# Scheduling priority of the residual updates and the first-half norm statistics in the Strassen–Winograd down-projection of the FFN tail

A Trainium2 kernel in Tile, reviewed for correctness before it was run.

## The reference

~~~python
import math
import jax, jax.numpy as jnp
from jax import lax
import numpy as np
D_MODEL = 1024
BATCH = 1
SEQ = 512
DEPTH = 1
D_RNN = 1280
RNN_BLOCK = 64
N_RNN_BLOCKS = D_RNN // RNN_BLOCK
CONV_WIDTH = 4
LRU_C = 8.0
N_HEADS_MLA = 16
QK_NOPE = 64
QK_ROPE = 32
V_HEAD = 64
Q_LORA = 384
KV_LORA = 256
ROPE_THETA = 10000.0
Q_BLOCK = 128
D_FF = 2816
FFN_CONV = 3
EPS = 1e-6
D_IN = D_RNN + Q_LORA + KV_LORA + QK_ROPE + 2 * D_MODEL
kernel_name = "hybrid_rglru_mla_convffn_adaln"
def rmsnorm(x, g):
    xf = x.astype(jnp.float32)
    y = xf * lax.rsqrt(jnp.mean(xf * xf, axis=-1, keepdims=True) + EPS)
    return (y * g.astype(jnp.float32)).astype(x.dtype)
def causal_dwconv(x, w, b):
    K = w.shape[0]
    S = x.shape[1]
    xp = jnp.pad(x, ((0, 0), (K - 1, 0), (0, 0)))
    y = xp[:, 0:S] * w[0]
    for k in range(1, K):
        y = y + xp[:, k:k + S] * w[k]
    return y + b
def rotary(x, positions):
    half = QK_ROPE // 2
    inv_freq = ROPE_THETA ** (-jnp.arange(half, dtype=jnp.float32) / half)
    ang = positions.astype(jnp.float32)[..., None] * inv_freq
    ang = ang.reshape(ang.shape[:2] + (1,) * (x.ndim - 3) + (half,))
    cos, sin = jnp.cos(ang), jnp.sin(ang)
    xf = x.astype(jnp.float32)
    x1, x2 = xf[..., :half], xf[..., half:]
    out = jnp.concatenate([x1 * cos - x2 * sin, x2 * cos + x1 * sin], axis=-1)
    return out.astype(x.dtype)
def rg_lru(xc, positions, w_a, b_a, w_x, b_x, lru_param):
    B, S, W = xc.shape
    xb = xc.reshape(B, S, N_RNN_BLOCKS, RNN_BLOCK)
    r = jax.nn.sigmoid(jnp.einsum('bsnd,nde->bsne', xb, w_a).reshape(B, S, W) + b_a)
    i = jax.nn.sigmoid(jnp.einsum('bsnd,nde->bsne', xb, w_x).reshape(B, S, W) + b_x)
    log_a = -LRU_C * r.astype(jnp.float32) * jax.nn.softplus(-lru_param.astype(jnp.float32))
    a = jnp.exp(log_a)
    mult = jnp.sqrt(-jnp.expm1(2.0 * log_a))
    reset = (positions == 0)[..., None]
    a = jnp.where(reset, 0.0, a)
    mult = jnp.where(reset, 1.0, mult)
    bterm = mult * (i * xc).astype(jnp.float32)
    def combine(lhs, rhs):
        a1, b1 = lhs
        a2, b2 = rhs
        return a1 * a2, a2 * b1 + b2
    _, h = lax.associative_scan(combine, (a, bterm), axis=1)
    return h.astype(xc.dtype)
def causal_block_attention(q, k, v):
    B, S, H, Dk = q.shape
    Dv = v.shape[-1]
    nb = S // Q_BLOCK
    scale = 1.0 / math.sqrt(Dk)
    qb = q.reshape(B, nb, Q_BLOCK, H, Dk).transpose(1, 0, 2, 3, 4)
    kpos = jnp.arange(S)
    def one_block(args):
        qi, blk = args
        s = jnp.einsum('bqhd,bkhd->bhqk', qi, k).astype(jnp.float32) * scale
        qpos = blk * Q_BLOCK + jnp.arange(Q_BLOCK)
        mask = kpos[None, :] <= qpos[:, None]
        s = jnp.where(mask[None, None], s, -jnp.inf)
        p = jax.nn.softmax(s, axis=-1).astype(v.dtype)
        return jnp.einsum('bhqk,bkhd->bqhd', p, v)
    o = lax.map(one_block, (qb, jnp.arange(nb)))
    return o.transpose(1, 0, 2, 3, 4).reshape(B, S, H * Dv)
def setup_inputs(seed: int = 0) -> dict:
    key = jax.random.key(seed)
    ks = jax.random.split(key, 32)
    def nrm(k, shape, fan_in, mult=1.0):
        return jax.random.normal(k, shape, jnp.float32) * (mult * fan_in ** -0.5)
    def gain(k, shape):
        return 1.0 + 0.02 * jax.random.normal(k, shape, jnp.float32)
    def bias(k, shape):
        return 0.01 * jax.random.normal(k, shape, jnp.float32)
    L = DEPTH
    a0 = jax.random.uniform(ks[10], (L, D_RNN), jnp.float32, 0.9, 0.999)
    s0 = a0 ** (1.0 / LRU_C)
    lru_param = jnp.log(s0) - jnp.log1p(-s0)
    positions = (jnp.arange(SEQ, dtype=jnp.int32)[None, :]
                 + jax.random.randint(ks[31], (BATCH, 1), 0, SEQ, dtype=jnp.int32))
    return {
        "x": jax.random.normal(ks[0], (BATCH, SEQ, D_MODEL), jnp.float32),
        "c": jax.random.normal(ks[1], (BATCH, D_MODEL), jnp.float32),
        "positions": positions,
        "w_ada": nrm(ks[2], (L, D_MODEL, 6 * D_MODEL), D_MODEL, 0.5),
        "b_ada": bias(ks[3], (L, 6 * D_MODEL)),
        "norm1_g": gain(ks[4], (L, D_MODEL)),
        "w_in": nrm(ks[5], (L, D_MODEL, D_IN), D_MODEL),
        "conv_w": nrm(ks[6], (L, CONV_WIDTH, D_RNN), CONV_WIDTH),
        "conv_b": bias(ks[7], (L, D_RNN)),
        "w_gate_a": nrm(ks[8], (L, N_RNN_BLOCKS, RNN_BLOCK, RNN_BLOCK), RNN_BLOCK),
        "b_gate_a": bias(ks[9], (L, D_RNN)),
        "w_gate_x": nrm(ks[11], (L, N_RNN_BLOCKS, RNN_BLOCK, RNN_BLOCK), RNN_BLOCK),
        "b_gate_x": bias(ks[12], (L, D_RNN)),
        "lru_param": lru_param,
        "q_norm_g": gain(ks[13], (L, Q_LORA)),
        "w_uq": nrm(ks[14], (L, Q_LORA, N_HEADS_MLA * (QK_NOPE + QK_ROPE)), Q_LORA),
        "kv_norm_g": gain(ks[15], (L, KV_LORA)),
        "w_ukv": nrm(ks[16], (L, KV_LORA, N_HEADS_MLA * (QK_NOPE + V_HEAD)), KV_LORA),
        "w_proj_rnn": nrm(ks[17], (L, D_RNN, D_MODEL), D_RNN),
        "w_proj_mla": nrm(ks[18], (L, N_HEADS_MLA * V_HEAD, D_MODEL), N_HEADS_MLA * V_HEAD),
        "w_out": nrm(ks[19], (L, D_MODEL, D_MODEL), D_MODEL),
        "norm2_g": gain(ks[20], (L, D_MODEL)),
        "w_up": nrm(ks[21], (L, D_MODEL, 2 * D_FF), D_MODEL),
        "ffn_conv_w": nrm(ks[22], (L, FFN_CONV, 2 * D_FF), FFN_CONV),
        "ffn_conv_b": bias(ks[23], (L, 2 * D_FF)),
        "w_down": nrm(ks[24], (L, D_FF, D_MODEL), D_FF),
        "final_g": gain(ks[25], (D_MODEL,)),
    }
def reference(x, c, positions, w_ada, b_ada, norm1_g, w_in, conv_w, conv_b,
              w_gate_a, b_gate_a, w_gate_x, b_gate_x, lru_param, q_norm_g, w_uq,
              kv_norm_g, w_ukv, w_proj_rnn, w_proj_mla, w_out, norm2_g, w_up,
              ffn_conv_w, ffn_conv_b, w_down, final_g):
    B, S, D = x.shape
    H = N_HEADS_MLA
    c_act = jax.nn.silu(c)
    for l in range(DEPTH):
        mod = c_act @ w_ada[l] + b_ada[l]
        shift1, scale1, gate1, shift2, scale2, gate2 = [m[:, None, :] for m in jnp.split(mod, 6, axis=-1)]
        h = rmsnorm(x, norm1_g[l]) * (1.0 + scale1) + shift1
        proj = h @ w_in[l]
        o0 = D_RNN
        o1 = o0 + Q_LORA
        o2 = o1 + KV_LORA
        o3 = o2 + QK_ROPE
        o4 = o3 + D_MODEL
        x_rnn, q_lat, kv_lat, k_rope, g_rnn, g_mla = (
            proj[..., :o0], proj[..., o0:o1], proj[..., o1:o2],
            proj[..., o2:o3], proj[..., o3:o4], proj[..., o4:])
        xc = causal_dwconv(x_rnn, conv_w[l], conv_b[l])
        y_rnn = rg_lru(xc, positions, w_gate_a[l], b_gate_a[l], w_gate_x[l], b_gate_x[l], lru_param[l])
        q = (rmsnorm(q_lat, q_norm_g[l]) @ w_uq[l]).reshape(B, S, H, QK_NOPE + QK_ROPE)
        q_rope = rotary(q[..., QK_NOPE:], positions)
        q = jnp.concatenate([q[..., :QK_NOPE], q_rope], axis=-1)
        kv = (rmsnorm(kv_lat, kv_norm_g[l]) @ w_ukv[l]).reshape(B, S, H, QK_NOPE + V_HEAD)
        k_nope, v = kv[..., :QK_NOPE], kv[..., QK_NOPE:]
        k_r = jnp.broadcast_to(rotary(k_rope, positions)[:, :, None, :], (B, S, H, QK_ROPE))
        k = jnp.concatenate([k_nope, k_r], axis=-1)
        y_mla = causal_block_attention(q, k, v)
        merged = (jax.nn.sigmoid(g_rnn) * (y_rnn @ w_proj_rnn[l])
                  + jax.nn.sigmoid(g_mla) * (y_mla @ w_proj_mla[l]))
        x = x + gate1 * (merged @ w_out[l])
        h2 = rmsnorm(x, norm2_g[l]) * (1.0 + scale2) + shift2
        u = causal_dwconv(h2 @ w_up[l], ffn_conv_w[l], ffn_conv_b[l])
        u_gate, u_val = u[..., :D_FF], u[..., D_FF:]
        x = x + gate2 * ((jax.nn.silu(u_gate) * u_val) @ w_down[l])
    return rmsnorm(x, final_g)
_drawn_inputs = setup_inputs
def setup_inputs(seed=0):
    import zlib
    import numpy as np
    out = dict(_drawn_inputs(seed))
    spreads = {}
    factors = {'b_ada': 4.174,
     'norm1_g': 8.0,
     'conv_b': 7.509,
     'b_gate_a': 64.0,
     'b_gate_x': 60.9,
     'q_norm_g': 8.0,
     'w_uq': 2.799,
     'kv_norm_g': 8.0,
     'norm2_g': 8.0,
     'ffn_conv_b': 33.048,
     'final_g': 7.867}
    for name, (base, spread) in spreads.items():
        noise = np.random.default_rng([zlib.crc32(name.encode()), seed]).standard_normal(out[name].shape)
        drawn = base * np.exp(spread * noise) if base else spread * noise
        out[name] = __import__('jax').numpy.asarray(drawn.astype(out[name].dtype))
    for name, factor in factors.items():
        out[name] = (out[name] * factor).astype(out[name].dtype)
    return out
~~~

## The kernel before

This version gave wrong values:

~~~text
output 0 (1, 512, 1024): relative error 7.003e-01 (under 2e-2 is asked for); farthest at (0, 294, 654): -74.47742462158203 for 32.82236862182617
~~~

Parts that the change does not touch are left out, as marked.

~~~python
import math
from contextlib import ExitStack
import numpy as np
import concourse.bass as bass
import concourse.tile as tile
from concourse import mybir
from concourse.masks import make_identity
from concourse._compat import with_exitstack
F32 = mybir.dt.float32
F32R = mybir.dt.float32r
I32 = mybir.dt.int32
AF = mybir.ActivationFunctionType
ALU = mybir.AluOpType
ADD, SUB, MUL = ALU.add, ALU.subtract, ALU.mult
PSUM = bass.MemoryType.PSUM
P = 128
D = 1024
T = 512
NK = D // P
D_RNN = 1280
NR = D_RNN // P
QL = 384
KVL = 256
ROPE = 32
HEADS = 16
NOPE = 64
VH = 64
D_FF = 2816
NF = D_FF // P
EPS = 1e-6
LAT = QL + KVL + ROPE
_VCOLS = {}
_n = 0
for _name, _w in (("c", NK), ("n1", NK), ("b_sh1", NK), ("b_sc1", NK), ("qg", QL // P), ("kg", KVL // P),
                  ("n2", NK), ("b_sc2", NK), ("b_sh2", NK), ("cw", 4 * NR), ("cb", NR), ("ba", NR), ("bx", NR), ("lru", NR),
                  ("fw", 3 * 2 * NF), ("fb", 2 * NF)):
    _VCOLS[_name] = (_n, _w)
    _n += _w
NV = _n
NV0 = _VCOLS["n2"][0]
ZERO_AT = 200.0
LATB = 7
WAB = 8
CUT = 256
SQV = (1,)
AHD = 1000
AHH = 100
AHP = 100
AHA = 120
AHW = 40
POSK = 8
AHEAD = 100
LAG = 1
ORDL = False
AHC = 20
AHT = 50
ORD = True
ORDM = 3
ORDO = False
ORDE = False
AHL = 0
AHQ = 0
AHR = 50
AHM = 100
AHO = 0
WARM = 4
RAW = 3
BOOST = 100
LOW = 200
PRE = 8
QF = 2
PUTE = 'gpsimd'
FB = {0: 'tr', 1: 'tr', 2: 'acc', 12: 'acc', 14: 'fil'}
QB, KT = 5, 4
PT = 4
PB = {"tr": 3, "fil": 1, "gm": 1, "acc": 3}
FILLS = (1, 1, 1, 1, 1, 1, 1, 0, 0, 2, 2, 1, 1, 1, 0, 1)
ADA = (0, 1, 1, 0, 1, 1, 1, 1, 1, 2, 1, 1, 2, 3, 3, 2)
RFILL = (0, 0, 1, 1, 1, 1, 1, 1, 1, 0)
LASTK = 6
DPAIRS = 5
TTN = 1
AHE = 100
SQB = (1, 0, 2, 3)
EARLY = 4
STRASSEN = (5,7,9,11,13,15,17)
G2J = 18
ROOM = -1
QUEUES = {
    "PE": """
        0-8 b-c 9 d a e-u w-x 1h-1i v 10 13 y 1j 16 19 1c z 1k 11 14 12 15 22-25 17-18 1a-1b 1d-1g 1l 1o 1m 2n-2q 1n
        1p-21 26-27 29 38-3b 28 2a-2m 2r 3t-3w 2s-37 3c-3s 3x 40 43 46 49 3y-3z 41-42 44-45 47-48 4a-4b 4e-4g 4c-4d
        4h-4w 5j-5k 4x-5i 5l 7s-7t 5m-5r 7j-7q 7u-80 5s-66 7r 67-68 81-82 69-6v 83-89 6w-78 8m-8r 79-7c 91 94 9a 7d
        92-93 9b 95-99 9c ba 8s-90 bb-bd bj-bk be-bi bl 7e-7h 9d-9h 9l 9i-9k 9m 7i 9n-9y 8a-8h 9z-ab bm-bp ac-ae
        bq-bt 8i af-ao bu bw-bz cp cs cy bv 8j-8l c0 ct-cx c1-c3 cq-cr ap-ax cz-d0 ea ed-ei eb-ec ay-b1 ej-el b2
        c4-cc b3-b9 dj-do cd-cl d1-d5 d9 d6-d8 da cm-co dy dp-dr db-dc em-et dd-di ds-dt eu-ev du-dx fg fj fp-fq
        fk-fo fh-fi fr ew dz ex hp-hr e0 g2-gd hs-hx ey e1 ez e2 f0 e3 f1 e4 f2 e5 fs-fz f3 e6 ge-gp g0 gq-gt g1
        e7-e9 gy-h3 gu-gx hy-hz j4 j7 i0 f4 j8-jc j5-j6 f5 jd-jf h4-hc f6-f7 i1-i5 i9 i6-i8 ia f8-fd ib-id ij-ir
        jg-jj ie-ii fe-ff jk-jn kp ks ky-kz kt jo-jp ku-kx kq-kr l0 jq jy-jz jr-ju k0 hd k1 he k2 hf k3 hg-hi jv-jx
        hj-hm lj-ll hn-ho lm-lt k4-k5 ng-ni k6-kc l1 l5-l9 l2-l4 la nj-nr lb-lf lu m5-mg lg-li is-ix mh-ms iy-j1 lv
        lz m3 m0-m2 lw-ly n1-n6 m4 j2-j3 kd mt-mx p7-pa my-n0 pb-pf ke-kf n7-nf ns-nw o0 nx-nz o1 kg-km o2-o6 kn pg
        ko o7-o9 ph-pi r4 r7-rc r5-r6 oa-oi rd-rf oj-om q1-q6 pj pn-pr pk-pm ps on-ow pt ox pu-px q7-qa py-q0 qb-qf
        oy-p6 rg-rn sa sd-si sb-sc sj-sk sw ro-rp sl ua-ui rq-rx sx-t7 uj-ul qg-qj sm sq-st sn-sp t8-tb su-sv tc-tj
        qk-qt tk-tm ts-tu tn-to tv-tx tp-tr um uq-ut vg vj vp un-up vh-vi vk-vo uu-uv vq-vr qu-qv uw-v0 qw-r1 v1-v3
        r2-r3 wa wd wj-wk we-wi wb-wc wl vs-vz ry-s9 ty-u9 w0-w5 wm-wn w6 wo-wp v4 wq-wt w7-w9 v5-v7 wu-wv v8-v9
        ww-wx 104-107 wy-x3 va-vf x4-z4 108-109 z5-z8 10a-10v z9-zf 112-113 zg-zh 114-11d zi 10w 10z zj 110 10x-10y
        111 11e-11p zk-zp 11w-11x zq-zs 11y-127 zt-zz 128-129 100-103 11q 11t 12a-12c 11u 11r-11s 11v 12d-12j
        12q-12t 13e-13f 12u-12v 13g-13p 12w-12z 13q-13r 130-136 13s-141 12k-12p 137-13d 148-14h 14w-14x 14i-14n
        14y-157 142-147 158-159 14o-14s 15a-15j 14t-14v 15q-15v 16e-16f 15w-15x 16g-16p 15y-163 16q-16r 164-165
        16s-16z 15k 170-171 15n 166-167 15l-15m 15o-15p 168-16d 178-17v 172 175 17w 173-174 176-177 17x-18h 18q-18r
        18i-18j 18s-18y 19e-19f 18z-190 19g-19p 18k 18n 191-193 18l-18m 18o-18p 194 19q-19r 195 19s-1a1 196-19d
        1a8-1a9 1aw-1ax 1aa-1aj 1ay-1b7 1ak-1an 1a2 1a5 1b8-1b9 1ao 1a3-1a4 1a6 1ba-1bj 1a7 1ap-1av 1bq-1bv 1ce-1cf
        1bw-1bx 1cg-1cp 1by-1c1 1cq-1cr 1c2-1c5 1cs-1d1 1c6-1cd 1bk-1bm 1d8-1d9 1bn-1bp 1da-1dh 1d2 1d5 1di-1dl 1d6
        1d3-1d4 1d7 1dw 1dm-1dv 1dx-1ej 1eq-1et 1fk-1fl 1eu 1fm-1fv 1ek-1ep 1ev-1ez 1fw-1fx 1f0 1ge-1gf 1fy-1gd
        1gg-1ip 1f1 1iq 1f2 1ir 1f3 1is 1f4 1it 1f5 1iu 1f6 1iv 1f7-1fj 1iw-1jq 1kk-1kl 1jr-1kb 1kx 1kc-1kd 1ky
        1ke-1kg 1ko 1kh 1kp 1ki 1kq 1kj 1l0-1l2 1kr 1ku-1kw 1l6-1l8 1ks-1kt 1kz 1l9-1la 1l3-1l4 1li 1lc 1l5 1lb
        1ll-1lm 1lj-1lk 1lu-1lw 1ld-1le 1km-1kn 1lo-1lq 1lf-1lh 1ln 1lx-1ly 1m6-1m8 1mi-1mk 1m0 1mu 1m1-1m2 1lr
        1mv-1mw 1ls-1lt 1lz 1m9-1ma 1mc-1md 1n6 1me 1m3 1n7-1n8 1m4-1m5 1mb 1ml-1mm 1mo-1mq 1mf-1mh 1mn 1mx-1my
        1n0-1n2 1mr-1mt 1mz 1n9-1na 1n3-1n5 1nb 1o8-1oc 1nc-1nz 1od-1ou 1o0-1o7 1ov 1p4-1pr 1q0-1q2 1ow-1p3 1q3-1qn
        1ps 1pw-1py 1pt-1pv 1pz 1qo-1qv""",
    "DVE": """
        0-3 a 4 b 5-9 c-k o l-m p-q n u-w s r t 10-12 y x z 16 14 17-18 13 15 1c-1d 1a 1e 19 1b 1i 1g 1j 1f 1h 1o 1u
        1p 1v-1w 1k 1q 1x 1l 1y bs br 1z 1m 20 1s 21 1r 22 1t 1n 23 27-28 24-26 2d-2e 2g 2f 2i 2h 33-35 39 36-37
        2j-2m 38 2n-2p 29 2v-2y 3a-3c 2a 2z 31 3d 30 32 3e 2b 3f 2q av ax 2r aw 2s ay 2t-2u az-b1 2c b2-b5 3g 3j
        b6-b8 3h b9-bb 3i 3m bc-bf 3k 3x bg-bh 3p 3l bi 3q-3s bj 3t bk-bq 49 3n 4a-4c 3o 3y 3u 4d 3v 48 3w 3z 42 40
        45 4e-4f 4p 41 43 4i 4g 44 4o 4r 4h 4s-4t 4q 46 4u 50 47 4v 58-5c 4j-4k 53 4l 57 56 4m 51 4n 52 4w-4y 5h 5q
        5d-5e 4z 5f 54 5r 5j 5i 55 5k-5l 63 5m 64-65 5s 5n-5o 5g 5v 5t 5y 5p 61 5w 5u 66 5x 67 6k-6n 6c 6o 62 5z 68
        60 69-6a 6j 6t 6d-6f 6b 6g 6q 6p 6h-6i 71-74 6r 6w 6u 75 70 6s 6v 7b-7d 6z 7a 7j 6x 7v 76-77 6y 7k 78 7e
        7w-7y 7f 7l 79 7z 7u 7m 7o 7r 7g-7h 7p 7i 8f 7q 8a 8g-8h 84 7n 8c 7s 80-81 7t 8d 82 8e 8o 8i 8b 83 8j 8x-8z
        85-87 90 88 8r 8w 8p 8l 8k 8q 8u 8m 89 91 97 8s-8t 8v 92 99 98 9a 93-94 9b 9g 9c 9h 8n 9r-9u 9i 9v 95 9p 9l
        9d 9j 9e 96 9f 9q 9m 9k a4 9n 9w-9x a5-a7 9y a8 a1 ae-af 9o ad ag a9-aa ah a2 9z-a0 a3 bt ab am ai-aj ac
        ak-al an-ao c9 cb ap ca cc-cd cf aq ce cg-ch ar cj ci cl cn ck as cm co bu at bv c0 bw cp bx au by-bz cq c2
        cv c1 dj c3 d4 c4 cr dk c5 cs c6 ct c7 d5 cu c8 dl-dm da cx do d6 cw d7 e3 cy d8 cz dp e4 d0 d9 d1-d2 dq du
        d3 e5 dr dn dc e6 db e8 ds dd dt de en-eo df e9 dg dw ee dv dh ep e7 eq es di dx ea dy eb f7 et f8 ec dz-e0
        ed e1 eu ey f9 e2 er ev eg fa fc ef ew eh ex ei fr-fs ej fb ek fd el fi ez em ft-fu f0 fe fw ff-fg f1 gb fh
        gc f2 fx f3-f4 g2 fk f5 fj gd f6 fv ge fy gg fl fz fm g0 fn gv g1 gh fo gw fp g4 fq gi gm gx gf gy h0 gj g3
        gk g5 gl g6 h1 hf g7 hg g8-g9 h2 h6 h3 gz hh h4 ga go hk h5 gn hi hl gp h8 h7 hm hj gq h9 hq ha gr hr hb gs
        hv hc gt hd gu he hn-ho hw-hx hp i1 hy-hz i2 i6 i3 i7-i8 ic i9-ia id ih ie ii if ij hs in ht i4 hu i0 io i5
        ib ig is ik-il it im iu-iv ip-ir iw-iz je-jf j0-j1 jg-jk j2 j8 j3 j9 jb j4-j5 jc j6 jl j7 ja jd jm-js ju-jx
        jz jt jy k0-k5 kc-kd k7-ka k6 kb ke-ki kp-kq kk-kn kr-kv kj ko kx-l0 kw l1""",
    "Activation": """
        0-3 6-7 4 8 5 9-n p o q s r t v-w u x-y 11 z-10 12 17-18 13-15 1g-1p 1w 16 1u 1q 1v 1r 1a 1y 8h-8i 19 1b
        1s-1t 1x 1d 1c 1e 1z 22 20-21 25 23 2f 24 28-29 26 2a-2b 27 2g 2c-2d 1f 2q 2e 2h 2s-2v 2k 2i 2n 2w-2x 33 2j
        2l 30 2y 2m 32 2z 2o 3c 2p 34-36 3k 3f 3l-3m 2r 3i 3n 3d 37 31 3e 38-39 3s 3a 40 3o-3p 3b 3q 3g 41 3h 3t-3w
        42 3x-3y 3r 45 43 48 3z 3j 4b 46 44 47 4l 4d-4g 49 4o 4h 4a 4i-4j 4p 4w 4q-4s 4k 4n 4t 4z 4u 4m 4x 4v 4y
        54-55 4c 52 56-57 5j 50 58-59 51 5a 5k-5l 5b-5f 5m 5o 5r 5u 5g-5h 5p 5i 5v-5w 5q 64 5x 62 5n 5s 5y-60 5t 6f
        53 65 61 67-6a 6i 6g 63 6b-6d 6h 6l 6o-6p 6j 6q-6r 6k 6m 6s-6t 74 66 6e 6u 75 6x-6z 76 70 6v 7e-7g 79 7h 71
# ... lines 148 to 160 left out
def block_kernel(ctx, tc, a):
    nc = tc.nc
    V, S, G, PE = nc.vector, nc.scalar, nc.gpsimd, nc.tensor
    dma, put = nc.sync.dma_start, getattr(nc, PUTE).dma_start
    ALL = slice(0, T)
    cp = ctx.enter_context(tc.tile_pool(name="cp", bufs=1))
    sb = ctx.enter_context(tc.tile_pool(name="sb", bufs=1))
    ps = ctx.enter_context(tc.tile_pool(name="ps", bufs=1, space=PSUM))
    dr = ctx.enter_context(tc.tile_pool(name="dr", bufs=1, space=bass.MemoryType.DRAM))
    uid = [0]
    def phase(name):
        return tc.tile_pool(name=name, bufs=1, reuse_waits="tile")
    def st(pool, tag, bufs, shape, dt=F32):
        uid[0] += 1
        return pool.tile(list(shape), dt, tag=tag, bufs=bufs, name=f"{tag}{uid[0]}")
# ... lines 176 to 193 left out
    class Stream:
# ... lines 195 to 197 left out
        def get(self, col):
# ... lines 199 to 208 left out
            return self.hls[u], col - u * self.cut
    def mm3(out, w, wo, wn, x, xs, start, stop):
        wh, wl = w[:, 0, wo:wo + wn], w[:, 1, wo:wo + wn]
        PE.matmul(out, wh, x[:, 0, xs], start=start, stop=False)
        PE.matmul(out, wh, x[:, 1, xs], start=False, stop=False)
        return PE.matmul(out, wl, x[:, 0, xs], start=False, stop=stop).ins
    chained = None
    def in_order(on=True):
        return tc.issue_after(chained) if on and chained is not None else ExitStack()
    def project(out, stream, m, kn, xs, ks=None, low=0, ahead=0, order=False):
        nonlocal chained
        ks = range(kn) if ks is None else ks
        with tc.high_priority(offset=BOOST if low else ahead):
            ws = [stream.get((m * kn + k) * P) for k in ks]
        with tc.high_priority(offset=-low), in_order(order):
            for k, (w, o) in zip(ks, ws):
                last = mm3(out, w, o, P, xs(k), ALL, k == 0, k == kn - 1)
        if order:
            chained = last
    ident = cp.tile([P, P], F32, name="ident")
    make_identity(nc, ident)
    ones_r = cp.tile([P, P], F32R, name="ones")
    G.memset(ones_r.bitcast(F32), 1.0)
    ones = ones_r.bitcast(F32)
    cc = cp.tile([P, 3], F32, name="cc")
    epsc, half, neg1 = (cc[:, i:i + 1] for i in range(3))
    for t, v in ((epsc, EPS), (half, 0.5), (neg1, -1.0)):
        G.memset(t, v)
    mask = cp.tile([P, T], F32, name="mask")
# ... lines 238 to 240 left out
    vec0 = cp.tile([P, NV0], F32, name="vec0")
    with tc.high_priority(offset=AHD + 600):
        dma(vec0, a["vec"][:, :NV0])
    vec1 = cp.tile([P, NV - NV0], F32, name="vec1")
    cst = cp.tile([P, 3], F32, name="cst")
    with tc.high_priority(offset=AHD - 200):
        dma(cst[:, :2], a["cst"])
    reset = cp.tile([P, T], F32, name="reset")
    sums = cp.tile([P, 4, HEADS], F32, name="sums")
# ... lines 250 to 253 left out
    cact = cp.tile([P, NK], F32, name="cact")
# ... lines 255 to 273 left out
    with phase("p_start") as p0:
# ... lines 275 to 280 left out
        with tc.high_priority(offset=AHD):
            last_crow = V.tensor_tensor(crow, ident.unsqueeze(1).broadcast_to([P, NK, P]),
                                        cact.unsqueeze(2).broadcast_to([P, NK, P]), MUL).ins
        wb = bank("gm")
        warm = PE.matmul(wb, ones, mask, start=True, stop=True).ins
# ... lines 286 to 293 left out
        def squares(lo, hi, after):
            for t in range(lo, hi):
                junk = st(p0, "junk", 2, [P, D])
                if t in SQV:
                    with tc.high_priority(offset=AHD), tc.issue_after(last_crow):
                        V.tensor_tensor_reduce(out=junk, in0=xs_[t], in1=xs_[t], scale=1.0, scalar=0.0, op0=MUL,
                                               op1=ADD, accum_out=ssq4[:, t:t + 1])
                else:
                    with tc.high_priority(offset=AHD), tc.issue_after(after):
                        S.activation(junk, xs_[t], AF.Square, accum_out=ssq4[:, t:t + 1])
        rest = []
        def norm(lo, hi):
# ... lines 306 to 325 left out
        def positions():
# ... lines 327 to 329 left out
            tw = st(p0, "tw", 1, [P, 4, T])
            posf, red, tmp, rr = (tw[:, i, :] for i in range(4))
            V.tensor_copy(posf, posi)
            V.tensor_scalar(reset, posf, 0.0, -ZERO_AT, ALU.is_equal, MUL)
            V.tensor_scalar(posf, posf, cst[:, 0:1], None, MUL)
            MAGIC = 12582912.0
# ... lines 336 to 341 left out
            PI = float(np.float32(3.1415925))
            V.tensor_scalar(rr, rr, PI, -PI, ALU.min, ALU.max)
            V.scalar_tensor_tensor(tmp, rr, -1.0, rr, MUL, ALU.max)
            V.tensor_scalar(tmp, tmp, -1.0, math.pi / 2.0, MUL, ADD)
            with tc.issue_after(last_sqrt):
                S.activation(cs, tw[:, 2:4, :], AF.Sin)
            V.tensor_scalar(cs[:, 1, :], cs[:, 1, :], cst[:, 1:2], None, MUL)
        SWAP = [(i + 16) % 32 for i in range(32)]
# ... lines 350 to 357 left out
        def modulation1(k):
# ... lines 359 to 361 left out
            with tc.high_priority(offset=AHD + 200 if k == 0 else AHD):
                for e in range(2):
                    dma(was[e], a["w_adat"][2 * k + e])
                load_lat(k)
            for e, wa in enumerate(was):
                if (k, e) == (0, 1):
                    with tc.issue_after(mods[0]):
                        normed, last_sqrt, last_nm = norm(2, 4)
                with ExitStack() as behind:
# ... lines 371 to 373 left out
                    mods.append(V.tensor_tensor_reduce(out=wa, in0=wa, in1=crow, scale=1.0,
                                                       scalar=vc(("b_sc1", "b_sh1")[e], k), op0=MUL, op1=ADD,
                                                       accum_out=ab[:, e:e + 1]).ins)
            with tc.high_priority(offset=AHA):
                V.scalar_tensor_tensor(ab[:, 0:1], ab[:, 0:1], 1.0, vc("n1", k), ADD, MUL)
# ... lines 379 to 407 left out
        def latents(k):
# ... lines 409 to 414 left out
            if k == 0:
                for p, (pw, px) in enumerate(((0, 0), (0, 1), (1, 0))):
                    for m in range(5):
                        PE.matmul(lat[m], w2[pw][:, m * P:m * P + P], h[:, k, px], start=p == 0, stop=False)
# ... lines 419 to 421 left out
            with in_order(ORDL):
                for m in range(5):
                    for p, (pw, px) in enumerate(((0, 0), (0, 1), (1, 0))):
                        PE.matmul(lat[m], w2[pw][:, m * P:m * P + P], h[:, k, px], start=False,
                                  stop=k == NK - 1 and p == 2)
# ... lines 427 to 487 left out
    with phase("p_attn") as p1:
# ... lines 489 to 494 left out
        for i in range(2):
            S.activation(w[:, i, :], lat[3 + i], AF.Square)
            S.activation(kvf[:, i, :], lat[3 + i], AF.Copy, scale=vc("kg", i))
        V.tensor_tensor(w[:, 0, :], w[:, 0, :], w[:, 1, :], ADD)
# ... lines 499 to 501 left out
        for i in range(3):
            S.activation(w2[i], lat[i], AF.Square)
            o = hl(sb, "R", 4)
            S.activation(o[:, 0, :], lat[i], AF.Copy, scale=vc("qg", i))
# ... lines 506 to 510 left out
        pb = bank("tr")
        for i, sq in enumerate((kv_sq, q_sq)):
            for t in range(4):
                PE.matmul(pb[:, 4 * i + t:4 * i + t + 1], sq[:, t * P:(t + 1) * P], ones[:, 0:1],
# ... lines 515 to 517 left out
        SCALE = 1.0 / math.sqrt(NOPE + ROPE)
# ... lines 519 to 552 left out
        KD = NOPE + ROPE
        POFF = [0, 128, 384, 768]
# ... lines 555 to 602 left out
        def head_a(hd):
# ... lines 604 to 609 left out
            for qb in SQB:
# ... lines 611 to 615 left out
                for qd in {SQB[0]: SQB[:1], SQB[2]: SQB[1:3], SQB[3]: SQB[3:]}.get(qb, ()):
                    n = (qd + 1) * P
                    V.tensor_tensor_reduce(out=pt[:, POFF[qd]:POFF[qd] + n], in0=sc[qd], in1=mask[:, T - n:],
                                           scale=1.0, scalar=-3e38, op0=ADD, op1=ALU.max,
                                           accum_out=mx[:, qd:qd + 1])
            V.tensor_tensor(mx, mx, nqsc, MUL)
            for qb in (3, 2, 1, 0):
                n = (qb + 1) * P
                pq = pt[:, POFF[qb]:POFF[qb] + n]
                S.activation(pq, pq, AF.Exp, scale=qsc[:, qb:qb + 1], bias=mx[:, qb:qb + 1],
                             accum_out=sm[:, qb:qb + 1])
            places = []
            for cols in ([(0, 0)], [(1, 0), (3, 384)], [(2, 0)]):
# ... lines 629 to 639 left out
        def head_b(hd, places):
            v = vt[hd // 4]
            yb = bank("tr")
            for i, (kb, pth, off) in enumerate(places):
                n = (4 - kb) * P
                vv = v[kb // 2][:, kb % 2, (hd % 4) * P:(hd % 4) * P + P]
# ... lines 646 to 652 left out
        def modulation2():
            t, crow = raw(), st(p1, "crow", 1, [P, D])
            dma(crow, a["c"].partition_broadcast(P))
            with tc.high_priority(offset=-LOW):
                S.activation(t, crow, AF.Tanh, scale=0.5)
                V.scalar_tensor_tensor(crow, t, 1.0, crow, ADD, MUL)
            for e, (o, b) in enumerate(((A2, "b_sc2"), (B2, "b_sh2"))):
                for k in range(NK):
                    w = raw()
                    dma(w, a["w_adat"][2 * NK + NK * e + k])
                    with tc.high_priority(offset=-LOW):
                        for i in range(TTN):
                            c = slice(i * D // TTN, (i + 1) * D // TTN)
                            V.tensor_tensor_reduce(out=w[:, c], in0=w[:, c], in1=crow[:, c], scale=0.5,
                                                   scalar=o[:, k:k + 1] if i else vc(b, k), op0=MUL, op1=ADD,
                                                   accum_out=o[:, k:k + 1])
                    yield
                if e == 0:
# ... lines 671 to 740 left out
    with phase("p_rnn") as p2:
# ... lines 742 to 746 left out
        def rnn_tile(j):
# ... lines 748 to 756 left out
            ga, gx = bank("acc"), bank("acc")
            for i, o in enumerate((ga, gx)):
                with tc.high_priority(offset=AHR):
                    wt, wo = wgt.get((2 * j + i) * P)
# ... lines 761 to 778 left out
        def sums_rows():
# ... lines 780 to 786 left out
            rd = dr.tile([HEADS // 4, 2, 2, T], F32, name="rd")
# ... lines 788 to 832 left out
        for t in range(4):
            dma(xr[t], a["x"][t * P:(t + 1) * P, :])
        x1p = [st(sb, "T", 2, [P, 2, D]) for _ in range(2)]
        x1 = [x1p[t // 2][:, t % 2, :] for t in range(4)]
        ob = [bank(t) for t in ("acc", "acc", "acc", "gm")]
        def resid(b, t, half):
            c = slice(half * T, half * T + T)
            V.tensor_tensor(x1[t][:, c], b, g1[:, c], MUL)
            V.tensor_tensor(x1[t][:, c], x1[t][:, c], xr[t][:, c], ADD)
        for k in range(NK):
            with tc.high_priority(offset=AHO):
# ... lines 844 to 848 left out
        def part_ssq(t, col):
            junk = st(sb, "R", 4, [P, T])
            S.activation(junk, x1[t][:, :T], AF.Square, accum_out=col)
            V.tensor_scalar(col, col, 1.0 / D, EPS, MUL, ADD)
        s0 = [small(1, f"s0{t}") for t in range(4)]
        for t in range(4):
            resid(ob[t], t, 0)
            part_ssq(t, s0[t])
        wo.alloc = lambda u: hl(p2, "yr", 8)
        h2 = st(sb, "A", 1, [P, NK, 2, T], F32R)
        for t in range(4):
# ... lines 860 to 868 left out
            ssq = small(1, "ssq")
            S.activation(f[:, :T], x1[t][:, T:], AF.Square, accum_out=ssq)
            r = rstd_col(ssq, D, eps=s0[t])
            V.tensor_scalar(f, x1[t], r[:, 0:1], -0.5, MUL, MUL)
            for i in range(2):
                b = bank("tr", (P, 4, P))
# ... lines 875 to 887 left out
    def queue_order():
# ... lines 889 to 892 left out
        for name, table in QUEUES.items():
# ... lines 894 to 897 left out
            for before, after in zip(order, order[1:]):
                tc.add_manual_dep(after, before.name, mybir.DependencyInfo(
                    mybir.DependencyClass.NoSync, mybir.DependencyReason.DATA), reason="order")
    queue_order()
    with phase("p_ffn") as p3:
# ... lines 903 to 913 left out
        HT, HK = T // 2, NK // 2
        tok2 = (slice(0, HT), slice(HT, T))
        def h_part(e, n):
            return [(h2[:, HK * e + k], tok2[n]) for k in range(HK)]
        def h_whole(e, n):
            o = st(p3, "ff", NF, [P, HK, HT])
            V.tensor_tensor(o, h2[:, HK * e:HK * e + HK, 0, tok2[n]].bitcast(F32),
                            h2[:, HK * e:HK * e + HK, 1, tok2[n]].bitcast(F32), ADD)
            return o
        def t_part(src, pool, tag, bufs):
            o = [hl(pool, tag, bufs) for _ in range(2)]
            for i in range(2):
                split(o[i], 0, T, src.rearrange("p k n -> p (k n)")[:, i * T:i * T + T])
            return [(o[k // 2], slice(k % 2 * HT, k % 2 * HT + HT)) for k in range(HK)]
        Ts = []
        def t_parts():
# ... lines 930 to 947 left out
        def prod(out, w, x, start, stop):
            for k, (xk, s) in enumerate(x):
                wh, wl = w[:, 0, k * P:k * P + P], w[:, 1, k * P:k * P + P]
                for e, (we, xe) in enumerate(((wh, 0), (wh, 1), (wl, 0))):
                    last = PE.matmul(out, we, xk[:, xe, s], start=start and k == 0 and e == 0,
                                     stop=stop and k == HK - 1 and e == 2, skip_group_check=True).ins
# ... lines 954 to 969 left out
        def front(w, q11, q12, qs1, qs2, qs4, qs3, q22):
            nonlocal chained
            X, Y_, Z = bank("acc"), bank("tr"), bank("tr")
            x, y_, z = (b[:, :HT] for b in (X, Y_, Z))
            p1, p2, p5 = w[:, 2, :HT], w[:, 2, HT:], w[:, 3, :HT]
            with in_order():
                prod(x, q11, h_part(0, 0), True, False)
                prod(y_, q12, h_part(1, 0), True, True)
                S.activation(p1, x, AF.Copy)
                prod(z, qs1, Ts[0], True, False)
                V.tensor_tensor(w[:, 0, :HT], y_, p1, ADD)
                prod(x, qs2, Ts[1], False, False)
                S.activation(p5, z, AF.Copy)
                prod(z, qs4, h_part(1, 1), False, True)
                S.activation(p2, x, AF.Copy)
                V.tensor_tensor(w[:, 0, HT:], z, p2, ADD)
                chained = prod(x, qs3, Ts[2], False, False)
                V.tensor_tensor(w[:, 1, HT:], x, p5, ADD)
            return x, q22
        def last_product(w, x, q22):
            nonlocal chained
            with in_order():
                chained = prod(x, q22, Ts[3], False, True)
            S.activation(w[:, 1, :HT], x, AF.Copy)
        def conv(j, i, u, src):
            cj = i * NF + j
# ... lines 996 to 1006 left out
        for j in range(NF):
# ... lines 1008 to 1034 left out
            if G2J <= j < G2J + 4:
                next(g2_it)
                g2 = next(g2_it)
            if j == G2J + 3:
                ada_row(g2, 1.0)
                fg = st(sb, "R", 4, [P, D])
                dma(fg, a["fg"].partition_broadcast(P))
                V.tensor_scalar(fg[:, T:], fg[:, T:], -0.5, None, MUL)
        def resid2(b, t, half):
            c = slice(half * T, half * T + T)
            w = st(sb, "Y", 2, [P, T])
            V.tensor_tensor(w, b, g2[:, c], MUL)
            V.tensor_tensor(x1[t][:, c], x1[t][:, c], w, ADD)
        wd = Stream(a["w_dn"])
        KO = NF - 2 * DPAIRS
        fs = st(sb, "A", 1, [P, DPAIRS, 3, 2, HT], F32R)
        forms = []
        def halves(x):
            return x.rearrange("p (e n) -> p e n", n=HT)
        def f_forms(i):
            f0, f1 = ff[KO + 2 * i], ff[KO + 2 * i + 1]
            w = st(sb, "Y", 2, [P, 4, T])
            for e, f in enumerate((f0, f1)):
                V.tensor_tensor(w[:, e, :], f[:, 0, :].bitcast(F32), f[:, 1, :].bitcast(F32), ADD)
            f11, f21, f12, f22 = (w[:, e, n * HT:n * HT + HT] for e in range(2) for n in range(2))
            s1, s2, s3, s4 = (w[:, 2 + e, n * HT:n * HT + HT] for e in range(2) for n in range(2))
            V.tensor_tensor(s1, f21, f22, ADD)
            V.tensor_tensor(s2, s1, f11, SUB)
            V.tensor_tensor(s3, f11, f21, SUB)
            V.tensor_tensor(s4, f12, s2, SUB)
            q = fs[:, i]
            S.activation(q[:, 0:2, 0, :], halves(w[:, 2, :]), AF.Copy)
            V.tensor_tensor(q[:, 0:2, 1, :], halves(w[:, 2, :]), q[:, 0:2, 0, :].bitcast(F32), SUB)
            S.activation(q[:, 2, 0, :], s3, AF.Copy)
            V.tensor_tensor(q[:, 2, 1, :], s3, q[:, 2, 0, :].bitcast(F32), SUB)
            split(f0, HT, HT, s4)
            lo, hi = slice(0, HT), slice(HT, T)
            forms.append({1: f0[:, :, lo], 2: f1[:, :, lo], 3: f0[:, :, hi], 4: f1[:, :, hi],
                          5: q[:, 0], 6: q[:, 1], 7: q[:, 2]})
        def w_forms(c, i):
            with tc.high_priority(offset=AHEAD):
                r = raw()
                dma(r, a["w_dn"][(c * NF + KO) // 2 + i])
                q = [hl(sb, t, 2) for t in ("whl", "whg", "whl", "whg")]
                split(q[0], 0, HT, r[:, :HT])
                split(q[1], 0, T, r[:, T:])
                low = halves(r[:, :T])
                V.tensor_tensor(low, halves(r).rearrange("p (e f) n -> p e f n", f=2)[:, :, 1, :], low, SUB)
                V.tensor_tensor(r[:, T + HT:], r[:, T + HT:], r[:, :HT], SUB)
                V.tensor_tensor(r[:, T:T + HT], r[:, T:T + HT], r[:, T + HT:], SUB)
                split(q[2], 0, T, r[:, :T])
                split(q[3], 0, T, r[:, T:])
            lo, hi = slice(0, HT), slice(HT, T)
            return {1: q[0][:, :, lo], 2: q[1][:, :, lo], 3: q[1][:, :, hi], 5: q[2][:, :, lo], 7: q[2][:, :, hi],
                    4: q[3][:, :, lo], 6: q[3][:, :, hi]}
        def strassen_down(c, tags):
            b = {n: bank(tag, (P, 2, HT)) for n, tag in tags}
            for i in range(DPAIRS):
                f, w = forms[i], w_forms(c, i)
                for n in ((1, 2, 3, 5, 7, 4, 6), (1, 2, 5, 3, 6, 7, 4))[i == DPAIRS - 1]:
                    for e in range(2):
                        s = slice(e * P, e * P + P)
                        for m, (fe, we) in enumerate(((0, 0), (0, 1), (1, 0))):
                            PE.matmul(b[n][:, e, :], f[n][:, fe, s], w[n][:, we, :], start=i == e == m == 0,
                                      stop=i == DPAIRS - 1 and m == 2, skip_group_check=True)
            y = st(sb, "Y", 2, [P, 4, 2, HT])
            u, c11, p5, e = (y[:, n] for n in range(4))
            u3 = st(sb, "Y", 2, [P, 4, 2, HT])
            tmp, u3 = u3[:, 1], u3[:, 0]
            S.activation(u, b[1], AF.Copy)
            V.tensor_tensor(c11, b[2], u, ADD)
            S.activation(p5, b[5], AF.Copy)
            V.tensor_tensor(e, b[3], p5, ADD)
            V.tensor_tensor(u, b[6], u, ADD)
            V.tensor_tensor(u3, b[7], u, ADD)
            V.tensor_tensor(e, e, u, ADD)
            V.tensor_tensor(u, u3, b[4], SUB)
            V.tensor_tensor(p5, p5, u3, ADD)
            for n, x in enumerate((c11, e, u, p5)):
                o = c * T + n % 2 * HT
                V.tensor_tensor(tmp, x, g2[:, o:o + HT].unsqueeze(1).broadcast_to([P, 2, HT]), MUL)
                xs = x1p[n // 2][:, :, o:o + HT]
                V.tensor_tensor(xs, xs, tmp, ADD)
        ob = [bank(t) for t in ("acc", "acc", "acc", "fil")]
        for k in range(KO):
            with tc.high_priority(offset=AHEAD):
                w, _ = wd.get(k * T)
            for t in range(4):
                mm_tok(ob[t], ff[k], tok(t), w, k == 0, k == KO - 1)
            if k % 2 and k // 2 < DPAIRS:
                f_forms(k // 2)
        for t in range(4):
            resid2(ob[t], t, 0)
        strassen_down(0, ((1, "tr"), (2, "tr"), (5, "tr"), (3, "acc"), (6, "acc"), (4, "acc"), (7, "gm")))
        s0 = [small(1, f"s0{t}") for t in range(4)]
        xf = [st(sb, "R", 4, [P, 2, T]) for _ in range(2)]
        xf = [xf[t // 2][:, t % 2, :] for t in range(4)]
        for t in range(4):
            w = xf[t]
            S.activation(w, x1[t][:, :T], AF.Square, accum_out=s0[t])
            V.tensor_scalar(s0[t], s0[t], 1.0 / D, EPS, MUL, ADD)
            V.scalar_tensor_tensor(w, x1[t][:, :T], -0.5, fg[:, :T], MUL, MUL)
        strassen_down(1, ((1, "fil"), (2, "tr"), (3, "tr"), (5, "tr"), (7, "acc"), (4, "acc"), (6, "gm")))
        parts = [(t, 0, T, bank("tr")) for t in range(3)]
        parts += [(3, i * T // 2, T // 2, bank(b, (P, T // 2))) for i, b in enumerate(("fil", "acc"))]
        def mm_part(part, k, w, start, stop):
            t, o, n, b = part
            lt, s = ff[k], tok(t)
            PE.matmul(b, lt[:, 0, s], w[:, 0, o:o + n], start=start, stop=False)
            PE.matmul(b, lt[:, 0, s], w[:, 1, o:o + n], start=False, stop=False)
            PE.matmul(b, lt[:, 1, s], w[:, 0, o:o + n], start=False, stop=stop)
        for k in range(KO - LASTK):
            with tc.high_priority(offset=AHEAD):
                w, _ = wd.get((NF + k) * T)
            for part in parts:
                mm_part(part, k, w, k == 0, False)
        wl = st(sb, "A", 1, [P, LASTK, 2, T], F32R)
        for i in range(LASTK // 2):
            r = raw()
            dma(r, a["w_dn"][(NF + KO - LASTK) // 2 + i])
            for e in range(2):
                split(wl[:, 2 * i + e], 0, T, r[:, e * T:e * T + T])
        for part in parts:
            t, o, n, b = part
            if o == 0:
                w = st(sb, "Y", 2, [P, 2, T])
            for i in range(LASTK):
                mm_part(part, KO - LASTK + i, wl[:, i], False, i == LASTK - 1)
            c, cx = slice(o, o + n), slice(T + o, T + o + n)
            V.tensor_tensor(w[:, 1, c], b, g2[:, cx], MUL)
            V.tensor_tensor(x1[t][:, cx], x1[t][:, cx], w[:, 1, c], ADD)
            ssq = small(4, "rs")[:, :1]
            S.activation(w[:, 1, c], x1[t][:, cx], AF.Square, accum_out=ssq)
            if o + n < T:
                V.scalar_tensor_tensor(s0[t], ssq, 1.0 / D, s0[t], MUL, ADD)
                continue
            r = rstd_col(ssq, D, eps=s0[t])
            V.scalar_tensor_tensor(w[:, 1, :], x1[t][:, T:], r[:, 0:1], fg[:, T:], MUL, MUL)
            S.activation(w[:, 0, :], xf[t], AF.Copy, scale=r[:, 0:1])
            dma(a["out"][t * P:(t + 1) * P, :].rearrange("p (e n) -> p e n", e=2), w)
def _cols(v):
    v = np.asarray(v)
    return np.ascontiguousarray(v.reshape(-1, P).T)
def _mk(w):
    K, M = w.shape
    return w.reshape(K // P, P, M // P, P).transpose(2, 1, 0, 3).reshape(M // P, P, K)
def _chunks(w, cols):
    m, p, k = w.shape
    return np.ascontiguousarray(w.transpose(1, 0, 2).reshape(p, m * k // cols, cols).transpose(1, 0, 2))
def _arrays(i):
    f = {k: np.asarray(v) for k, v in i.items()}
    w_ada, b_ada = f["w_ada"][0], f["b_ada"][0]
    sec = {n: slice(k * D, (k + 1) * D) for k, n in enumerate(("sh1", "sc1", "g1", "sh2", "sc2", "g2"))}
    cw, fw = f["conv_w"][0], f["ffn_conv_w"][0]
    parts = {"c": f["c"][0], "n1": f["norm1_g"][0], "n2": f["norm2_g"][0], "b_sh1": b_ada[sec["sh1"]],
             "b_sc1": b_ada[sec["sc1"]], "b_sc2": b_ada[sec["sc2"]], "b_sh2": b_ada[sec["sh2"]], "cw": cw.reshape(-1), "cb": f["conv_b"][0], "ba": f["b_gate_a"][0],
             "bx": f["b_gate_x"][0], "lru": f["lru_param"][0], "qg": f["q_norm_g"][0],
             "kg": f["kv_norm_g"][0], "fw": fw.reshape(-1), "fb": f["ffn_conv_b"][0]}
    o = {"c": f["c"][0], "x": f["x"][0], "pos": f["positions"][0]}
    o["vec"] = np.concatenate([_cols(parts[n]) for n in _VCOLS], axis=1)
    inv = (10000.0 ** (-(np.arange(16) / 16.0))).astype(np.float32)
    pp = np.arange(P)
    o["cst"] = np.stack([inv[pp % 16], np.where(pp % 32 < 16, -1.0, 1.0).astype(np.float32)], axis=1)
    two = np.stack([w_ada[:, sec["sc1"]], w_ada[:, sec["sh1"]]], axis=1)
    two = [two.reshape(D, 2, NK, P).transpose(2, 1, 3, 0).reshape(2 * NK, P, D)]
    o["w_adat"] = np.concatenate(two + [w_ada[:, sec[n]].T.reshape(NK, P, D) for n in ("sc2", "sh2")])
    names = ("g1", "g2")
    o["w_ada2"] = np.stack([w_ada[:, sec[n]].reshape(NK, P, D) for n in names])
    o["b_ada2"] = np.stack([b_ada[sec[n]] for n in names])
# ... lines 1204 to 1229 left out
    gt = np.zeros((NR, P, 2, P), np.float32)
    for e, n in enumerate(("w_gate_a", "w_gate_x")):
        w = f[n][0].reshape(NR, 2, 64, 64)
        for q in range(2):
# ... lines 1234 to 1242 left out
    o["w_dn"] = f["w_down"][0].reshape(NF // 2, 2, P, 2, T).transpose(3, 0, 2, 1, 4).reshape(NF, P, 1024)
    o["fg"] = f["final_g"]
    return {k: np.ascontiguousarray(v) for k, v in o.items()}
def kernel(**inputs):
# ... lines 1247 to 1251 left out
    args = {k[3:]: nc.dram_tensor(k, v.shape, mybir.dt.from_np(v.dtype), kind="ExternalInput").ap()
            for k, v in arrays.items()}
    args["out"] = nc.dram_tensor("out_y", (T, D), F32, kind="ExternalOutput").ap()
# ... lines 1255 to 1259 left out
~~~

## The change

The down-projection runs the last ten k-tiles as Strassen–Winograd products, then combines seven PSUM banks into four output quadrants and adds them, gated by `g2`, to the residual `x1`. The change places the gated adds, and the square sums and pre-scaling of the first output half, at priority `-LATE`. Vector and Scalar then first serve the work that feeds TensorE: splitting weights, forming operands and emptying banks. The residual updates fill the gaps, and the arithmetic stays the same.

~~~diff
--- before.py
+++ after.py
@@ -78,8 +78,9 @@
 ADA = (0, 1, 1, 0, 1, 1, 1, 1, 1, 2, 1, 1, 2, 3, 3, 2)
 RFILL = (0, 0, 1, 1, 1, 1, 1, 1, 1, 0)
 LASTK = 6
 DPAIRS = 5
+LATE = 100
 TTN = 1
 AHE = 100
 SQB = (1, 0, 2, 3)
 EARLY = 4
@@ -1109,13 +1110,14 @@
             V.tensor_tensor(u3, b[7], u, ADD)
             V.tensor_tensor(e, e, u, ADD)
             V.tensor_tensor(u, u3, b[4], SUB)
             V.tensor_tensor(p5, p5, u3, ADD)
-            for n, x in enumerate((c11, e, u, p5)):
-                o = c * T + n % 2 * HT
-                V.tensor_tensor(tmp, x, g2[:, o:o + HT].unsqueeze(1).broadcast_to([P, 2, HT]), MUL)
-                xs = x1p[n // 2][:, :, o:o + HT]
-                V.tensor_tensor(xs, xs, tmp, ADD)
+            with tc.high_priority(offset=-LATE):
+                for n, x in enumerate((c11, e, u, p5)):
+                    o = c * T + n % 2 * HT
+                    V.tensor_tensor(tmp, x, g2[:, o:o + HT].unsqueeze(1).broadcast_to([P, 2, HT]), MUL)
+                    xs = x1p[n // 2][:, :, o:o + HT]
+                    V.tensor_tensor(xs, xs, tmp, ADD)
         ob = [bank(t) for t in ("acc", "acc", "acc", "fil")]
         for k in range(KO):
             with tc.high_priority(offset=AHEAD):
                 w, _ = wd.get(k * T)
@@ -1130,11 +1132,12 @@
         xf = [st(sb, "R", 4, [P, 2, T]) for _ in range(2)]
         xf = [xf[t // 2][:, t % 2, :] for t in range(4)]
         for t in range(4):
             w = xf[t]
-            S.activation(w, x1[t][:, :T], AF.Square, accum_out=s0[t])
-            V.tensor_scalar(s0[t], s0[t], 1.0 / D, EPS, MUL, ADD)
-            V.scalar_tensor_tensor(w, x1[t][:, :T], -0.5, fg[:, :T], MUL, MUL)
+            with tc.high_priority(offset=-LATE):
+                S.activation(w, x1[t][:, :T], AF.Square, accum_out=s0[t])
+                V.tensor_scalar(s0[t], s0[t], 1.0 / D, EPS, MUL, ADD)
+                V.scalar_tensor_tensor(w, x1[t][:, :T], -0.5, fg[:, :T], MUL, MUL)
         strassen_down(1, ((1, "fil"), (2, "tr"), (3, "tr"), (5, "tr"), (7, "acc"), (4, "acc"), (6, "gm")))
         parts = [(t, 0, T, bank("tr")) for t in range(3)]
         parts += [(3, i * T // 2, T // 2, bank(b, (P, T // 2))) for i, b in enumerate(("fil", "acc"))]
         def mm_part(part, k, w, start, stop):
~~~

## The check

The check is the build for the chip, then a run in the instruction-level simulator with its race detector on. The run must end, and the outputs must be finite and agree with the reference within bounds. The ways it can end:

A. it passes
B. a data race: two accesses to the same memory (SBUF, PSUM or DRAM) that nothing orders, a PSUM bank conflict among them
C. a semaphore race: a wait that different increments can meet, or an increment or clear that is not ordered with a wait and can change what the wait sees
D. deadlock or hang: instructions wait on each other for ever, whether the build finds the cycle, the simulator stops, or the run times out
E. NaN or inf turns up in an output or on the way
F. wrong values: finite, but they differ from the reference by more than the check allows
G. a read of memory that was never written or still holds another tile's data, or an access out of bounds
H. the build refuses the kernel: no space, an operand or instruction that the hardware rules do not allow, or a check of the builder such as low-precision accumulation
I. the chip stops the program with an error

## The review, before the run

**What the change can affect.** It wraps existing instructions in `tc.high_priority(offset=-LATE)`. No operand, shape, tile or instruction count changes. Tile still derives read and write ordering from tile accesses, so a low priority moves an instruction only within its dependences. `QUEUES` is applied by `queue_order()` before `p_ffn` opens, so its numbering does not see these lines.

**Slots, tag `Y` (2).** `y` and `u3` of half 0 fill both slots until the delayed adds finish. Half 1's `S.activation(u, b[1], AF.Copy)` waits for them. The delayed adds need only `y`, `tmp`, `g2` and `x1`, none of which depends on half 1. Work of higher priority from `w_forms` runs out of `whl`/`whg` slots (2 each), after which the adds are chosen. No cycle.

**Banks.** Every bank of half 0 is read by lines outside the delayed block, the last being `V.tensor_tensor(u, u3, b[4], SUB)`. Banks are therefore not held by the low priority. Half 1 evacuates only after `Y` frees, which delays it and nothing more.

**Tags `R` and `A`.** `xf` is the last `R` user shown, after `fg`. `wl` takes `A` once `fs` is finished by half 1's matmuls. No cycle.

**Accumulation flags.** `start=i == e == m == 0` is true once per bank. It clears the whole bank's bits. The `e == 1` columns then overwrite on their first matmul and add afterwards, as the Trainium skill's PSUM page describes. Safe.

**`x1` ordering.** `resid2`, the gated adds, the Square and the scaling all touch `x1` through tracked tiles. Safe.

**Indices.** `(c * NF + KO) // 2 + i` is `11c + 6 + i`, which matches the `w_dn` layout of 11 pairs per column half. `f_forms` overwrites the upper half of `f0` with `s4`, and only k-tiles from `KO` = 12 up are touched; the plain matmuls read tiles below 12. Safe.

**Numerics: the algebra.** The previous version was already wrong, so the formulas need working out.
- The left forms are S1 = A21+A22, S2 = S1−A11, S3 = A11−A21 and S4 = A12−S2. All are standard.
- On the right, `low` becomes (B12−B11, B22−B12) = (T1, T3). In `r[:, T + HT:]`, B22−T1 = T2 is right.
- Next comes `V.tensor_tensor(r[:, T:T + HT], r[:, T:T + HT], r[:, T + HT:], SUB)`. This gives B21−T2, the negative of Winograd's T4 = T2−B21. Bank 4 therefore holds A22(B21−T2).
- The combination has U3 = P1+P6+P7 = A21·B11 + A22·T2. The wanted C21 is A21·B11 + A22·B21 = U3 + A22(B21−T2) = U3 **+** `b[4]`.
- The code does `V.tensor_tensor(u, u3, b[4], SUB)`. C21 is off by 2·A22(B21−T2), summed over five pairs.
- C11 = `b[2]`+P1, C12 = P3+P5+U2 and C22 = P5+U3 do not use bank 4 and are right.

**Match with the earlier report.** C21 (`n == 2`) goes to `x1p[1]`, tokens 256–511, columns `c*T` to `c*T+255`, that is 0–255 and 512–767. The reported farthest element is token 294, column 654, inside that quadrant. An error confined to a quarter of the output, plus its effect through the final norm on those rows, fits a relative error of 0.7. A missing ordering would not pick this quadrant so neatly.

The diff shows `V.tensor_tensor(u, u3, b[4], SUB)` as unchanged context, and `w_forms` is untouched. Delaying the add of a wrong `u` adds the same wrong `u`.

**Least trusted place:** the sign of product 4 between `w_forms` and the combination in `strassen_down`.

Chances: A 2%, B 1%, C 0.5%, D 2%, E 0.5%, F 92%, G 1%, H 0.5%, I 0.5%.

Forecast: F.

## The result

The version gave wrong values.

~~~text
output 0 (1, 512, 1024): relative error 7.003e-01 (under 2e-2 is asked for); farthest at (0, 294, 654): -74.47742462158203 for 32.82236862182617
~~~

## The repair

A later version passed the same check. Against the failing version:

~~~diff
--- before.py
+++ after.py
@@ -1103,19 +1103,19 @@
             u3 = st(sb, "Y", 2, [P, 4, 2, HT])
             tmp, u3 = u3[:, 1], u3[:, 0]
             S.activation(u, b[1], AF.Copy)
             V.tensor_tensor(c11, b[2], u, ADD)
             S.activation(p5, b[5], AF.Copy)
             V.tensor_tensor(e, b[3], p5, ADD)
             V.tensor_tensor(u, b[6], u, ADD)
             V.tensor_tensor(u3, b[7], u, ADD)
             V.tensor_tensor(e, e, u, ADD)
-            V.tensor_tensor(u, u3, b[4], SUB)
+            V.tensor_tensor(u, u3, b[4], ADD)
             V.tensor_tensor(p5, p5, u3, ADD)
             with tc.high_priority(offset=-LATE):
                 for n, x in enumerate((c11, e, u, p5)):
                     o = c * T + n % 2 * HT
                     V.tensor_tensor(tmp, x, g2[:, o:o + HT].unsqueeze(1).broadcast_to([P, 2, HT]), MUL)
                     xs = x1p[n // 2][:, :, o:o + HT]
                     V.tensor_tensor(xs, xs, tmp, ADD)
         ob = [bank(t) for t in ("acc", "acc", "acc", "fil")]
         for k in range(KO):
~~~

## Why

**The fault.** The right-hand operand of product 4 is formed with one sign, and the combination uses it with the other. The change in this version touches neither line.

In `w_forms`, the raw tile `r` holds B11 and B12 in its first half and B21 and B22 in its second. The steps are:
- `low` becomes T1 = B12−B11 and T3 = B22−B12.
- `V.tensor_tensor(r[:, T + HT:], r[:, T + HT:], r[:, :HT], SUB)` gives T2 = B22−T1.
- `V.tensor_tensor(r[:, T:T + HT], r[:, T:T + HT], r[:, T + HT:], SUB)` gives B21−T2.

The last value is the negative of the textbook Winograd operand T2−B21. It reaches product 4 through `4: q[3][:, :, lo]`. The left operand there is `4: f1[:, :, hi]`, which is A22. Bank 4 therefore accumulates A22(B21−T2) over the five pairs.

In `strassen_down`, `u3` holds U3 = P1+P6+P7. With S2 = A21+A22−A11 and S3 = A11−A21, this reduces to A21·B11 + A22·T2. The wanted lower-left quadrant is A21·B11 + A22·B21, which equals U3 + A22(B21−T2), that is U3 plus bank 4.

The code has `V.tensor_tensor(u, u3, b[4], SUB)`. Its result is off by −2·A22(B21−T2). This happens in both calls, once for each column half.

**How the message comes about.** In the loop over `(c11, e, u, p5)`, `u` is `n == 2`. It goes to `x1p[n // 2]`, which is `x1p[1]` and holds tokens 256 to 511. Its columns start at `o = c * T`, so they are 0–255 for `c` = 0 and 512–767 for `c` = 1.

The reported farthest element, (0, 294, 654), lies in the second of these blocks. There the value has the wrong sign as well as the wrong size. The final norm multiplies a whole row by one scale, so a wrong row scale by itself would not turn a sign. The element's own sum is wrong. The other columns of tokens 256–511 are harmed only through that row scale.

**The change under review.** It moves the gated adds and the first-half square sums to a lower priority and alters no operand. The report is the same before and after it, down to the farthest element and its value. Postponing the add of a wrong `u` adds the same wrong `u`.

**The repair.** One token changes: `SUB` becomes `ADD` in the line that combines `u3` with `b[4]`. This makes the quadrant U3 + A22(B21−T2), the wanted sum, so it is a cure and not a way of quieting the check. The `LATE` wrappers stay in the version that passed, so they had no part in the failure.

An equal repair would be to reverse the operands in `w_forms`, forming T2−B21, and to keep `SUB` in the combination. Not run.

**What is not settled.** The reports name one element and one relative error. They do not show the map of wrong elements, and the figure 0.7003 was not derived from the data. When or why the two signs parted cannot be read from the versions shown.

## On a chip

A chip would be expected to give the same kind of wrong output with no error raised: the check reported wrong values and nothing else, and the code computes U3 minus bank 4 instead of plus. This rests on the code and the simulator's reports; no chip run is shown.

## The review in hindsight

The forecast was right, and so was the cause. The step that decided it was to carry the forms through symbolically: "This gives B21−T2, the negative of Winograd's T4 = T2−B21", followed by the reduction of U3 and the finding that C21 needs "U3 **+** `b[4]`". The repair changes exactly that operator.

It was also right to take the earlier report of wrong values as evidence. The review looked for a fault in the lines that the diff left unchanged, and it closed the ordering questions about slots and banks first. The passing version keeps the delayed adds, which bears those closures out.

One step carries less weight than it was given: "A missing ordering would not pick this quadrant so neatly." The report names a single farthest element, and that element alone cannot show that the error keeps to a quadrant. The algebra stands without it. The turned sign at that element, which the review did not use, adds that the element's own sum is wrong and not only the scale of its row.

## What to carry to other kernels

In a Strassen–Winograd product, expand every operand and every combination down to the original blocks. A sign moved into an operand must be made up in the product's other operand or in every combination that uses the product. When a version is known to give wrong values and the change only moves instructions in priority, check the unchanged lines too, their arithmetic included, and not the new order alone. Map the reported element back to the loop trip that writes it, to choose which formula to check first.
